# A change to a kernel

A Trainium2 kernel in raw Bass. Each change is traced through the code before it is run; then its result is given, and at the end why.

## The inputs

From the reference program:

~~~python
D_MODEL = 1024
BATCH = 1
SEQ = 1024
DEPTH = 2
GRID_W = 64
CTX_LEN = 256
N_EVEN = (DEPTH + 1) // 2
N_ODD = DEPTH // 2
EPS = 1e-6
ROPE_BASE = 10000.0
BLOCK = 128
F_GROUPS = 4
F_GROUP_DIM = 128
F_WIDTH = F_GROUPS * F_GROUP_DIM
MLA_HEADS = 8
MLA_NOPE = 64
MLA_ROPE = 32
MLA_V = 64
MLA_Q_RANK = 384
MLA_KV_RANK = 256
MLA_WIDTH = MLA_HEADS * MLA_V
MLA_SCALE = 1.0 / math.sqrt(MLA_NOPE + MLA_ROPE)
EVEN_SPLITS = (F_WIDTH, F_WIDTH, MLA_Q_RANK, MLA_KV_RANK, MLA_ROPE, MLA_WIDTH)
EVEN_IN = sum(EVEN_SPLITS)
KV_COL0 = 2 * F_WIDTH + MLA_Q_RANK
KV_COL1 = KV_COL0 + MLA_KV_RANK + MLA_ROPE
EVEN_OUT = F_WIDTH + MLA_WIDTH
GQA_HEADS = 16
GQA_KV_HEADS = 4
GQA_GROUP = GQA_HEADS // GQA_KV_HEADS
GQA_HEAD_DIM = 64
WINDOW = 128
GQA_Q = GQA_HEADS * GQA_HEAD_DIM
GQA_KV = GQA_KV_HEADS * GQA_HEAD_DIM
GQA_WIDTH = GQA_Q
GQA_SCALE = 1.0 / math.sqrt(GQA_HEAD_DIM)
ODD_SPLITS = (GQA_Q, GQA_KV, GQA_KV, GQA_WIDTH)
ODD_IN = sum(ODD_SPLITS)
N_EVEN_2 = (DEPTH + 1) // 2
def setup_inputs(seed=0):
    out = dict(first_inputs(seed))
    for name, value in second_inputs(seed + 1).items():
        if name != "x":
            out[name + "_2"] = value
    return out
def setup_inputs(seed=0):
    import zlib
    import numpy as np
    out = dict(_drawn_inputs(seed))
    spreads = {}
    factors = {'norm_g': 7.305,
     'e_q_norm': 8.0,
     'e_kv_norm': 8.0,
     'o_sink': 8.0,
     'lru_b_a_2': 64.0,
     'lru_b_x_2': 49.539}
    for name, (base, spread) in spreads.items():
        noise = np.random.default_rng([zlib.crc32(name.encode()), seed]).standard_normal(out[name].shape)
        drawn = base * np.exp(spread * noise) if base else spread * noise
        out[name] = __import__('jax').numpy.asarray(drawn.astype(out[name].dtype))
    for name, factor in factors.items():
        out[name] = (out[name] * factor).astype(out[name].dtype)
    return out
~~~

## The kernel

This version passes the check below. Parts that the changes do not touch are left out, as marked.

~~~python
from contextlib import ExitStack
import math
import numpy as np
import concourse.bass as bass
from concourse import mybir
F32 = mybir.dt.float32
F32R = mybir.dt.float32r
BF16 = mybir.dt.bfloat16
U32 = mybir.dt.uint32
ALU = mybir.AluOpType
ACT = mybir.ActivationFunctionType
AX_X = mybir.AxisListType.X
P = 128
D = 1024
KT = D // P
# ... lines 16 to 19 left out
COLS = S + CTX
# ... lines 21 to 121 left out
def build(nc, A, out):
    with ExitStack() as ctx:
# ... lines 124 to 133 left out
        HT = sb("HT", [P, KT * COLS])
# ... lines 135 to 153 left out
        HTv = HT[:, :].rearrange("p (k c) -> p k c", k=KT)
        def work(off, n):
            return WORK[:, off:off + n]
# ... lines 157 to 214 left out
        layer_done = sem("layer_done")
# ... lines 216 to 495 left out
            return 3 if has_tail(p) else 2
        recip_at = {mla: 0, gqa: 2 * NT}
        QAT = work(0, 3840).rearrange("p (k c) -> p k c", k=3)
        KVA = W[:, chunk_at["kvat_held"] % WS, :]
        KVAT = W_R[:, chunk_at["kvat_held"] % WS, 0:2560].rearrange("p (k c) -> p k c", k=2)
        KVAT_LOW = E_HIGH[:, 0:2, :]
        KVN = [KVA[:, 2560:2912], KVA[:, 2912:3264]]
        KPT = work(3840, 1280)
        VM = work(7680, 5120).rearrange("p (t n) -> p t n", t=NT)
        QN = work(12800, 384)
        QT1 = [[WORK_R[:, 13184 + 1024 * n + 512 * m:13696 + 1024 * n + 512 * m].rearrange("p (h c) -> p h c", h=4)
                for m in range(2)] for n in range(2)]
        KVB_HIGH = W_R[:, chunk_at["kvb"] % WS, 2048:4096].rearrange("p (k s c) -> p k s c", k=2, s=2)
        KVB_LOW = E_HIGH[:, 4:6, 0:512]
        KVB_V_LOW = W_R[:, chunk_at["kvb"] % WS, 0:2048].rearrange("p (k h s c) -> p k h s c", k=2, h=MH, s=2)
        K_HIGH = [WORK_R[:, 15360:16640], WORK_R[:, 16640:17920], W_R[:, chunk_at["qb"] % WS, 2304:3584],
                  W_R[:, chunk_at["kt_held"] % WS, 2560:3840]]
        QAN = [work(3840, 384), work(4224, 384)]
        TMP1 = work(17920, 256)
        JUNK1 = [work(4608, 384), KVA[:, 3264:3520]]
        KT1 = HT[:, :].rearrange("p (h c) -> p h c", h=MH)
        KT1R = HT_R[:, :].rearrange("p (h c) -> p h c", h=MH)
        K_SPARE = W_R[:, chunk_at["mla_held"] % WS, 1792:3072]
        SECOND_HIGH = [K_SPARE] + [KT1R[:, i, :] for i in range(3)]
        UT = work(0, 5120).rearrange("p (g c) -> p g c", g=F_G)
        U = UT[:, :, CTX:].rearrange("p g (a c) -> p g a c", a=8)
        FS = work(15360, 2048).rearrange("p (j g c) -> p j g c", j=4, g=F_G)
        Z = [FS[:, 0], U[:, :, 0, :], U[:, :, 5, :], U[:, :, 2, :], U[:, :, 3, :], U[:, :, 1, :], U[:, :, 7, :], FS[:, 1]]
        ZC = [work(17408, 512).rearrange("p (g c) -> p g c", g=F_G), UT[:, :, P:CTX]]
        FP = [work(16384, 1024).rearrange("p (g r c) -> p g r c", g=F_G, r=2), U[:, :, 4::2, :]]
        KT2 = work(0, 5120).rearrange("p (h c) -> p h c", h=GKV)
        VG = work(5120, 2560).rearrange("p (t n) -> p t n", t=NT)
        KN2 = [work(7680, 512), work(8192, 512)]
        QN2 = [work(8704 + 256 * n, 256) for n in range(4)]
        QT2 = [MIXT[:, :, 0:CTX], HTv[:, :, 0:CTX]] + [
            W[:, g_held, 2048 * n:2048 * (n + 1)].rearrange("p (t c) -> p t c", t=NL) for n in range(2)]
        TMP2 = work(17920, 256)
        SUMT = [work(8192, GH), work(8208, GH)]
        VR = [work(0, 512), work(512, 512)]
        RN = [work(1024, 512), work(1536, 512)]
        RT = [work(2048, 512).rearrange("p (a c) -> p a c", a=4), work(2560, 512).rearrange("p (a c) -> p a c", a=4)]
        RSC = [work(3072, 512), work(3584, 512)]
        RST = work(4096, 256).rearrange("p (a c) -> p a c", a=2)
        ON = work(4352, 512)
        TMP3 = work(4864, 512)
        TMP3B = work(5376, 128)
        RKT = work(5504, 256).rearrange("p (a c) -> p a c", a=2)
        SQT = work(0, 4096).rearrange("p (k c) -> p k c", k=4)
        SKT = work(5888, 4096).rearrange("p (k c) -> p k c", k=4)
        SV = work(9984, 4096).rearrange("p (t n) -> p t n", t=NL)
        two = lambda o: HT[:, o:o + 1024].rearrange("p (h c) -> p h c", h=2)
        SE, SSP, SPT = [[two(o + 1024 * n) for n in range(2)] for o in (0, 2048, 4096)]
        SF = [HT[:, 6144 + 512 * n:6656 + 512 * n] for n in range(2)]
        SACC = [[HT[:, 7168 + 512 * (2 * n + g):7680 + 512 * (2 * n + g)] for g in range(2)] for n in range(2)]
        LOWER = HT[:, 9216:9344]
        def stick_chain(a):
            return [(a, g, kb) for kb in range(4) for g in (1, 0)], [(a, 1, kb) for kb in range(4, 8)]
        blocks = []
        for a in range(SH // 2):
            front, back = stick_chain(a)
            if a:
                front = [u for pair in zip(front[:3], tail) for u in pair] + front[3:]
            blocks += front + back[:1]
            tail = back[1:]
        blocks += tail
        decays = [n for n, (_, _, kb) in enumerate(blocks) if kb]
        def cols_of(n):
            _, g, kb = blocks[n]
            return P * max(0, kb - 4 * g)
        def z_at(n):
            o = 512 * (2 + 2 * (n % 3))
            return PS[:, o:o + 1024].rearrange("p (h c) -> p h c", h=2)
        HQ = work(8192, 4096).rearrange("p (t h c) -> p t h c", t=NL, h=HH)
        HB = W[:, held, :].rearrange("p (t h c) -> p t h c", t=NL, h=HH)
        HV = work(0, 4096).rearrange("p (t n) -> p t n", t=NL)
        LXW = S + CONV - 1
        LX = work(12288, LT * LXW).rearrange("p (k c) -> p k c", k=LT)
        XC = work(0, 4096).rearrange("p (k c) -> p k c", k=LT)
        LR = [work(8192, 1024), work(9216, 1024)]
        LTH, LM = work(10240, 1024), work(11264, 1024)
# ... lines 576 to 582 stand in the diff
        HDN, HQN = len(HD), len(HQB)
        def late_and_early(place, start, apart, size):
            hf = size // 2
            whole = place[:, :]
            return bass.AP(whole.tensor, whole.offset + start + hf,
                           [list(whole.ap[0]), [apart - hf, 2], [size, HH * P // size], [1, hf]])
        HAT = [HT[:, 6144:6656], HT[:, 6656:7168]]
        HQI, HKD, HKN = HT[:, 7168:7680], HT[:, 7680:8192], HT[:, 8192:8704]
        HS = HT[:, 8704:9216].rearrange("p (h c) -> p h c", h=HH)
        HON = HT[:, 9216:9728]
        HJ = HT[:, 9728:9856]
        NS = LEVELS + 2
        GW = TABL[:, :].rearrange("p (g c) -> p g c", g=8)
        def heads4(ap, n=4):
            return ap.rearrange("p (h c) -> p h c", h=n)
        block = ctx.enter_context(nc.Block())
        @block.tensor
        def _(pe):
            mm = nc.tensor.matmul
            used = [0]
            def done_with(ins, name):
                assert chunk_at[name] == used[0], name
                used[0] += 1
                return ins.then_inc(w_used, 1)
            def end_chunk(name):
                assert chunk_at[name] == used[0], name
                used[0] += 1
                pe.sem_inc(w_used, 1)
            def finish_unit(ins):
                ins.then_inc(unit_ready, 1)
            def project_t(key, w, f, c0, c1, by, k_rows=KT, src=None, m=P):
                bank = open_unit(pe, key, by)
                src = HTv if src is None else src
                for k in range(k_rows):
                    last = mm(bank[0:m, 0:c1 - c0], w[:, k, f:f + m], src[:, k, c0:c1], start=k == 0, stop=k == k_rows - 1)
                finish_unit(last)
                return last
            def project_n(key, t, w, f0, f1, by, k_rows=KT, src=None):
                bank = open_unit(pe, key, by)
                src = HTv if src is None else src
                for k in range(k_rows):
                    last = mm(bank[:, 0:f1 - f0], src[:, k, t * P:(t + 1) * P], w[:, k, f0:f1], start=k == 0, stop=k == k_rows - 1)
                finish_unit(last)
                return last
            def slab_split(name, k):
                pe.wait_ge(w_low, slabs_before[name] + k // slab_step[name] + 1)
            def three_passes(out, a, b_, k):
                mm(out, a[0], b_[0], start=k == 0, stop=False)
                mm(out, a[1], b_[0], start=False, stop=False)
                return mm(out, a[0], b_[1], start=False, stop=k == KT - 1)
            def h_split(b, i):
                if b == 0:
                    return pe.wait_ge(first_low, 6)
                pe.wait_ge(h_low, h_before[b, i] + len(h_cuts(b, i)))
            def split_t(b, key, name, f, g, by):
                bank = open_unit(pe, key, by)
                c0, c1 = TGL[g]
                h_split(b, c1 // P - 1)
                for k in range(KT):
                    slab_split(name, k)
                    fs = slice(f * P, (f + 1) * P)
                    last = three_passes(bank.rearrange("p (a c) -> p a c", a=2), (high_of(name)[:, k, fs], low_of(name)[:, k, fs]),
                                        (h_part(b, g, k), HTR[:, k, c0:c1].rearrange("p (a c) -> p a c", a=2)), k)
                finish_unit(last)
            def split_n(b, key, i, name, by):
                bank = open_unit(pe, key, by)
                width = high_of(name).shape[2]
                h_split(b, i)
                for k in range(KT):
                    slab_split(name, k)
                    c = i * P
                    last = three_passes(bank[:, 0:width], (h_tile_part(b, i, k), HTR[:, k, c:c + P]),
                                        (high_of(name)[:, k, :], low_of(name)[:, k, :]), k)
                finish_unit(last)
            def first_t(key, name, f, g, by):
                bank = open_unit(pe, key, by)
                c0, c1 = TG[g]
                for k in range(KT):
                    pe.wait_ge(first_low, 2 * g + k // 4 + 1)
                    slab_split(name, k)
# ... lines 663 to 938 left out
            pe.sem_inc(layer_done, 1)
# ... lines 940 to 1048 left out
            pe.sem_inc(layer_done, 1)
# ... lines 1050 to 1061 left out
            def head_pairs_out(tag, t, buf):
                transposes(("rot", tag, t), [buf[:, k * P:(k + 1) * P] for k in range(4)], "dve")
# ... lines 1064 to 1114 left out
            pe.sem_inc(layer_done, 1)
# ... lines 1116 to 1173 left out
            pe.sem_inc(layer_done, 1)
# ... lines 1175 to 1210 left out
            pe.sem_inc(layer_done, 1)
            def hg_level(t, m):
# ... lines 1213 to 1216 left out
                else:
                    pe.wait_ge(dve_to_pe, 8 + t * (LEVELS + 1) + m + 1)
                    i, hf, n = (t * LEVELS + m) % HQN, P >> (m + 1), P // 2
                    k = HK[:, t] if m == LEVELS - 1 else heads4(HKB[i])
                    if m == LEVELS - 1:
                        q = heads4(HQB[i][:, 0:HH * n])
                    else:
                        q = HQB[i].rearrange("p (h n c) -> p h n c", h=HH, c=2 * hf)[:, :, :, hf:2 * hf]
# ... lines 1225 to 1231 left out
            def hg_out(t):
# ... lines 1233 to 1238 left out
                for h in range(HH):
                    last = mm(bank[:, h * P:(h + 1) * P], HAT[t % 2][:, h * P:(h + 1) * P], HV[:, t, h * P:(h + 1) * P],
# ... lines 1241 to 1279 left out
            pe.sem_inc(layer_done, 1)
            boundary(4, "h_out")
        @block.scalar
        def _(act):
# ... lines 1284 to 1361 left out
            def boundary(b, first=None):
                tiles = [i for bb, i in bounds if bb == b]
                if b:
                    act.wait_ge(layer_done, closes[b])
# ... lines 1366 to 1627 left out
            act.wait_ge(layer_done, 3)
# ... lines 1629 to 1737 left out
            for t in range(NL):
                for s in range(NS):
                    n = t * NS + s
                    act.wait_ge(diff_ready, n + 1)
                    d = HD[n % HDN][:, 0:HH * P // 2] if s == LEVELS - 1 else HD[n % HDN]
# ... lines 1743 to 1749 left out
                    if s in (4, 5):
# ... lines 1751 to 1757 left out
                        for r in range(0, P, size):
                            ins = f(heads4(HAT[t % 2])[r:r + hf, :, r + hf:r + size],
# ... lines 1760 to 1767 left out
        def _(dve):
# ... lines 1769 to 2165 left out
            dve.wait_ge(layer_done, 1)
# ... lines 2167 to 2240 left out
            dve.wait_ge(layer_done, 2)
# ... lines 2242 to 2288 left out
            dve.wait_ge(layer_done, 3)
# ... lines 2290 to 2336 left out
            dve.wait_ge(layer_done, 4)
# ... lines 2338 to 2341 left out
            for ct in range(LT):
                v.memset(LX[:, ct, 0:CONV - 1], 0.0)
            for half_n in range(2):
                split_low(h_halves[half_n + 1])
                for g in range(2):
                    if half_n or g:
                        l_x_out(half_n, g)
            v.scalar_tensor_tensor(SM[:, 40:44], lam, -1.0, lam, ALU.mult, ALU.min)
            give(v.tensor_tensor(SM[:, 56:60], lbl, lbl, ALU.subtract))
            from_act()
            v.scalar_tensor_tensor(SM[:, 40:44], lam, 0.0, SM[:, 44:48], ALU.min, ALU.subtract)
            v.tensor_scalar(SM[:, 48:52], SM[:, 40:44], LRU_C, None, ALU.mult)
            v.tensor_scalar(SM[:, 52:56], SM[:, 40:44], -LRU_C, None, ALU.mult)
            v.reciprocal(SM[:, 56:60], SM[:, 60:64])
            v.tensor_tensor(SM[:, 60:64], SM[:, 60:64], SM[:, 56:60], ALU.mult)
            v.tensor_tensor(SM[:, 60:64], SM[:, 60:64], SM[:, 60:64], ALU.subtract)
            give(v.tensor_scalar(SM[:, 68:72], SM[:, 60:64], -1.0, 1.0, ALU.mult, ALU.add))
            from_act()
            split_low("l_gate1")
            for c0, c1 in TGL:
                for q in range(4):
                    landed(dve, ("l_x", q, c0))
            for ct in range(LT):
                cw = [VC[:, VB["conv_w"] + 4 * q + ct:VB["conv_w"] + 4 * q + ct + 1] for q in range(CONV)]
                cb = VC[:, VB["conv_b"] + ct:VB["conv_b"] + ct + 1]
                v.tensor_scalar(XC[:, ct, :], LX[:, ct, 0:S], cw[0], cb, ALU.mult, ALU.add)
                for q in range(1, CONV):
                    ins = v.scalar_tensor_tensor(XC[:, ct, :], LX[:, ct, q:q + S], cw[q], XC[:, ct, :], ALU.mult, ALU.add)
                tell_pe(ins)
            for ct in range(LT):
                a, x, ig = LR[ct % 2], XC[:, ct, :], LX[:, ct, 0:S]
                landed(dve, ("lg", ct, 1, 1))
                from_act()
                v.tensor_tensor(LM, a, a, ALU.mult)
                give(v.scalar_tensor_tensor(LM, LM, 1.0, LTH, ALU.add, ALU.mult))
                v.tensor_tensor(ig, ig, x, ALU.mult)
                from_act()
                v.memset(LM[:, 0:1], 1.0)
                v.tensor_tensor(ig, ig, LM, ALU.mult)
                v.tensor_tensor_scan(x, a, ig, 0.0, ALU.mult, ALU.add)
                m = MIXT[:, 4 + ct, CTX:]
                for c0, _ in TGL:
                    landed(dve, ("l_gate", ct, c0))
                v.tensor_tensor(m, m, x, ALU.mult).then_inc(lru_done, 1)
                split_low(h_halves[ct + 4])
            def by_tiles(name, dst, q, g, c0):
                bank = take(dve, (name, q, c0), "dve")
                v.tensor_copy(dst[:, 4 * g:4 * g + 4, q, :], bank.rearrange("p (t c) -> p t c", t=4)).then_inc(ev["dve"], 1)
            for half_n in range(2):
                for g, (c0, c1) in enumerate(TGL):
                    by_tiles("h_f", HB, 2 * half_n, g, c0)
                split_low(f"h_i{half_n}")
            for c0, c1 in TGL:
                for q in range(4):
                    landed(dve, ("h_f", q, c0))
            for u in range(3 * NL):
                if u == 12:
                    split_low("h_q0")
                if u == 2 * NL:
                    split_low("h_q1")
                if u % 2 == 0:
                    if u < 2 * NL:
                        copy_unit(("hv", u % NL, u // NL), HV[:, u % NL, 256 * (u // NL):256 * (u // NL) + 256], 256)
                    else:
                        g, q = (u // 2) % 2, 2 * ((u - 2 * NL) // 4)
                        by_tiles("h_q", HQ, q, g, TGL[g][0])
                if u >= 4 * HH:
                    continue
                h, r = divmod(u, 4)
                x = HB[:, :, h, :]
                if r == 0:
                    give(v.scalar_tensor_tensor(HA, x, -1.0, x, ALU.mult, ALU.min))
                if r == 2:
                    from_act()
                    v.scalar_tensor_tensor(HA, x, 0.0, HL_, ALU.min, ALU.subtract)
                    give(v.tensor_tensor(HTT, HA, x, ALU.subtract))
                    v.tensor_scalar(HA, HA, SM[:, 72 + h:73 + h], None, ALU.add)
                    for t in range(NL):
                        ins = v.tensor_tensor_scan(HB[:, t, h, :], HA[:, t, :], HA[:, t, :], 0.0, ALU.add, ALU.min)
                    from_act()
# ... lines 2422 to 2429 stand in the diff
                for q in range(4):
                    landed(dve, ("h_q", q, c0))
            masks = TABL[:, :].bitcast(U32).rearrange("p (m c) -> p m c", m=LEVELS + 1)
            def mask_in(t, m):
                bank = take(dve, ("hl", t, m), "dve")
                if m < LEVELS:
                    hf = P >> (m + 1)
                    late = lambda ap: ap.rearrange("p (h n c) -> p h n c", h=HH, c=2 * hf)[:, :, :, hf:2 * hf]
                    mask = masks[:, m, :].rearrange("p (n c) -> p n c", c=2 * hf)[:, :, hf:2 * hf]
# ... lines 2439 to 2444 stand in the diff
                d = HD[(t * NS + s) % HDN]
                dve.wait_ge(decay_ready, t * NS + s + 1)
                q, k = HQ[:, t, :, :], HK[:, t, :, :]
                if s < LEVELS:
                    n = t * LEVELS + s
                    size = P >> s
# ... lines 2451 to 2456 stand in the diff
                    else:
                        tell_pe(v.tensor_tensor(late_and_early(HT, 2048 + 512 * (n % HQN), 2048, size),
                                                late_and_early(WORK, 8192 + 512 * t, 4096, size),
                                                d.rearrange("p (r n c) -> p r n c", r=2, c=hf), ALU.mult))
                elif s == LEVELS:
                    if t:
                        pe_read(dve, ("ho", t - 1))
                    v.tensor_tensor(heads4(HQI), q, heads4(d), ALU.mult)
                    v.tensor_copy(SM[:, 76:80].unsqueeze(2), heads4(d)[:, :, P - 1:P])
                else:
                    tell_pe(v.tensor_tensor(heads4(HKD), k, heads4(d), ALU.mult))
            def normed_out(t):
                from_act()
                v.tensor_tensor(heads4(HON), heads4(HON), SM[:, 64:68].unsqueeze(2).to_broadcast([P, 4, P]), ALU.mult).then_inc(hon_ready, 1)
            def new_state(t):
                bank = take(dve, ("hkv", t), "dve")
                dve.wait_ge(hs_decayed, t + 1)
                v.tensor_tensor(HS, HSD, heads4(bank), ALU.add).then_inc(ev["dve"], 1)
            for t in range(NL):
                decayed(t, 0)
                if t >= 2:
                    into_mix(("rot", "h", t - 2), 0, CTX + (t - 2) * P)
                mask_in(t, LEVELS)
                decayed(t, 1)
                decayed(t, 2)
                for m in range(LEVELS):
                    if m + 3 < NS:
                        decayed(t, m + 3)
                    if m == 1 and t:
                        new_state(t - 1)
                    if m == 2:
                        landed(dve, ("hl", t, 0), ("hl", t, 1))
                    if m >= 2:
                        mask_in(t, m)
                    if m == 5 and t:
                        normed_out(t - 1)
            into_mix(("rot", "h", NL - 2), 0, CTX + (NL - 2) * P)
            normed_out(NL - 1)
            into_mix(("rot", "h", NL - 1), 0, CTX + (NL - 1) * P)
            dve.wait_ge(layer_done, 6)
            boundary(4)
        @block.gpsimd
        def _(pool):
            dma = pool.dma_start
            dma(BASE[:, :], A["t_base"]).then_inc(const_in, 16)
            dma(STAGE, A["t_stage"]).then_inc(const_in, 16)
            dma(SINK[:, :], A["o_sink"].broadcast_to([P, GH])).then_inc(const_in, 16)
            old = {0: None, 1: None, 2: X1, 3: X2, 4: X3}
            new = {1: X1, 2: X2, 3: X3, 4: out}
            def rows_of(b, i, table):
                r = i - NCT if i >= NCT else i
                if b < 2 and table is old:
                    src = A["x"][0] if i >= NCT else A["ctx"][0]
                else:
                    src = out[0] if table is new and b == 4 else table[b][:, :]
                return src[r * P:(r + 1) * P, :]
            def load(n):
                b, i = bounds[n]
                if n >= 2:
                    pool.wait_ge(xn_done, n - 1)
                    if n - 2 in stored:
                        pool.wait_ge(x_out[n % 2], 16 * stored[n - 2])
                dma(XIN[n % 2], rows_of(b, i, old)).then_inc(x_in[n % 2], 16)
            stored = {}
            count = [0, 0]
            for n, (b, i) in enumerate(bounds):
                if b and i >= NCT:
                    count[n % 2] += 1
                    stored[n] = count[n % 2]
            def store(n):
                b, i = bounds[n]
                pool.wait_ge(xn_done, n + 1)
                if n in stored:
                    dma(rows_of(b, i, new), XIN[n % 2]).then_inc(x_out[n % 2], 16)
            def log_decays():
# ... lines 2532 to 2541 stand in the diff
                    if s < LEVELS:
                        size = P >> s
                        hf = size // 2
                        bb = b.rearrange("p h (n c) -> p (h n) c", c=size)
                        late, early = [d[:, 256 * r:256 * r + 256].rearrange("p (n c) -> p n c", c=hf) for r in range(2)]
                        mid = bb[:, :, hf - 1:hf].to_broadcast([P, HH * P // size, hf])
                        if s < LEVELS - 1:
                            sub(early, mid, bb[:, :, 0:hf], ALU.subtract)
                        ins = sub(late, bb[:, :, hf:size], mid, ALU.subtract)
                    elif s == LEVELS:
                        ins = copy(heads4(d), b)
                    else:
                        ins = sub(heads4(d), b[:, :, P - 1:P].to_broadcast([P, HH, P]), b, ALU.subtract)
                    ins.then_inc(diff_ready, 1)
                    if t and s == 5:
                        sub(HSD, HS, SM[:, 76:80].unsqueeze(2).to_broadcast([P, HH, P]), ALU.mult).then_inc(hs_decayed, 1)
            for i in range(NT):
                dma(FIRST_X[i], rows_of(0, i, old)).then_inc(first_x_in[i], 16)
            pe_read(pool, ("f_gate", 0, 0))
            for n, (l, m) in enumerate(late_mods):
                if n:
                    pe_read(pool, ("mod",) + late_mods[n - 1])
                dma(LATE_MOD, rows_by_tile(mod_w[l], 512 * m, 512 * m + 512)).then_inc(mod_in, 16)
            dma(TABL[:, :], A["t_tabs"][0]).then_inc(tab_in, 16)
            pool.sem_inc(stream_out, 1)
            copy = nc.gpsimd.tensor_copy
            pool.wait_ge(k_rope_high, 1)
            for h in range(1, 4):
                copy(K_HIGH[h][64:96, :], K_HIGH[0][64:96, :]).then_inc(k_rope_all, 1)
            for h in range(4, MH):
                copy(KT1[64:96, h, :], KPT[64:96, :]).then_inc(k_rope_all, 1)
            pool.wait_ge(k_rope_low, 1)
            for h in range(1, 4):
                copy(KT1R[64:96, h, :], KT1R[64:96, 0, :]).then_inc(k_rope_all, 1)
            for a in (2, 3):
                for c0, _ in TG:
                    landed(pool, ("kt", a, c0))
            for i in range(4):
                pool.wait_ge(s_ready, mla.base + (half_jobs - 4 + i if i else 1))
                copy(SECOND_HIGH[i][0:M_QK, :], KT1[0:M_QK, 4 + i, :]).then_inc(k_high, 1)
                pool.wait_ge(k_high, i + 1)
                nc.gpsimd.tensor_tensor(KT1R[0:M_QK, 4 + i, :], KT1[0:M_QK, 4 + i, :], SECOND_HIGH[i][0:M_QK, :], ALU.subtract).then_inc(k_low, 1)
            def gqa_rows(t):
                pool.wait_ge(gqa_recip, t + 1)
                if t:
                    pe_read(pool, ("rt", "gqa", t - 1, 1))
                nc.gpsimd.tensor_copy(gqa.RX.rearrange("p a (h c) -> p a h c", h=2),
                                      RECIP.rearrange("p (a h) -> p a h", h=2).unsqueeze(3).to_broadcast([P, GH // 2, 2, 64])).then_inc(recip_ready, 1)
            def o_out_low(s_):
                n, k = divmod(s_, KT)
                name = f"o_out{n}"
                w = weights(pool, name)
                pool.wait_ge(w_high, slabs_before[name] + k + 1)
                nc.gpsimd.tensor_tensor(low_of(name)[:, k, :], w[:, k, :], high_of(name)[:, k, :], ALU.subtract).then_inc(w_low, 1)
            for b in range(1, 5):
                if b == 2:
                    done = 0
                    for t in range(NL):
                        gqa_rows(t)
                        while done < 2 * KT and done <= 4 * t and t:
                            o_out_low(done)
                            done += 1
                ns = [n for n, (bb, _) in enumerate(bounds) if bb == b]
                pool.wait_ge(layer_done, closes[b])
                if b in (1, 2):
                    dma(TABL[:, :], A["t_tabs"][b]).then_inc(tab_in, 16)
                if b >= 2:
                    dst, src = {2: (GB_OF[2][1], A["final_g"].rearrange("(a n) -> a n", a=1)),
                                3: (GB_OF[3][1], A["post_norm_w_2"][0:1, :]), 4: (GB_OF[4][0], A["post_norm_w_2"][1:2, :])}[b]
                    dma(dst, src.broadcast_to([P, D])).then_inc(bcast_in, 16)
                load(ns[0])
                if b == 1:
                    load(ns[1])
                    for j, n in FIRST_DIAG:
                        for q in range(4):
                            m = 16 + 4 * n + q
                            nc.gpsimd.tensor_tensor(FIRST_DIAG[j, n][:, q * P:(q + 1) * P], IDENT, MOD[:, 0, m, j:j + 1].to_broadcast([P, P]),
                                                    ALU.mult).then_inc(first_diag, 1)
                for n in ns:
                    if n + 1 in ns and not (b == 1 and n == ns[0]):
# ... lines 2622 to 2627 left out
                if b == 3:
                    pool.wait_ge(layer_done, 4)
# ... lines 2630 to 2666 left out
~~~

## The check

Each version is built for the chip and then run in the instruction-level simulator with its race detector on. The run must end, and the outputs must be finite and agree with the reference within bounds. A version can fail by a data race, a semaphore race, a deadlock, NaN or inf, wrong values, a read of memory that it has not written, or a refusal by the build. The simulator fills memory that was never written with NaN and refuses most reads of bytes that still belong to an earlier tile.

## Change 1, to the kernel above

~~~diff
--- before.py
+++ after.py
@@ -576,7 +576,7 @@
         HK = work(12288, 4096).rearrange("p (t h c) -> p t h c", t=NL, h=HH)
         HA, HTT = [work(8192 + 1024 * n, 1024).rearrange("p (t c) -> p t c", t=NL) for n in range(2)]
         HL_ = work(16400, 1024).rearrange("p (t c) -> p t c", t=NL)
-        HD = [HT[:, 512 * n:512 * n + 512] for n in range(4)] + [work(16400 + 512 * n, 512) for n in range(3)]
+        HD = [work(16400 + 512 * n, 512) for n in range(3)] + [HT[:, 512 * n:512 * n + 512] for n in range(4)]
         HQB = [HT[:, 2048 + 512 * n:2560 + 512 * n] for n in range(4)]
         HKB = [HT[:, 4096 + 512 * n:4608 + 512 * n] for n in range(4)]
         HSD = work(4096, 512).rearrange("p (h c) -> p h c", h=HH)
@@ -2422,8 +2422,6 @@
                     if h == HH - 1:
                         ins.then_inc(logs_ready, 1)
             dve.wait_ge(layer_done, 5)
-            for buf in HAT + HQB + HKB:
-                v.memset(buf, 0.0)
             tell_pe(v.memset(HS, 0.0))
             dve.wait_ge(tab_in, 64)
             for g, (c0, c1) in enumerate(TGL):
@@ -2439,6 +2437,8 @@
                     v.copy_predicated(late(HAT[t % 2]), mask.unsqueeze(1).to_broadcast([P, HH, P // (2 * hf), hf]),
                                       bank[:, 0:HH * P // 2].rearrange("p (h n c) -> p h n c", h=HH, c=hf)).then_inc(ev["dve"], 1)
                     return
+                if t < 2:
+                    v.memset(HAT[t], 0.0)
                 v.copy_predicated(heads4(HAT[t % 2]), masks[:, m, :].unsqueeze(1).to_broadcast([P, HH, P]),
                                   heads4(bank)).then_inc(ev["dve"], 1)
             def decayed(t, s):
@@ -2451,6 +2451,8 @@
                     hf = size // 2
                     if n >= HQN:
                         pe_read(dve, ("hl",) + divmod(n - HQN, LEVELS))
+                    if n < HQN:
+                        v.memset(HKB[n], 0.0)
                     if s == LEVELS - 1:
                         tell_pe(v.tensor_tensor(HQB[n % HQN][:, 0:HH * hf * P // size].rearrange("p (h c) -> p h c", h=HH),
                                                 q[:, :, 1::2], heads4(d[:, 0:HH * P // 2]), ALU.mult))
@@ -2532,10 +2534,11 @@
                 order = InOrder(pool, pool_step)
                 sub, copy = order.op(nc.gpsimd.tensor_tensor), order.op(nc.gpsimd.tensor_copy)
                 pool.wait_ge(logs_ready, 1)
-                pool.wait_ge(layer_done, 5)
                 for n in range(NL * NS):
                     t, s = divmod(n, NS)
                     d, b = HD[n % HDN], HB[:, t, :, :]
+                    if n == 3:
+                        pool.wait_ge(layer_done, 5)
                     if n >= HDN:
                         pt, ps = divmod(n - HDN, NS)
                         pool.wait_ge(dve_to_pe, 8 + pt * (LEVELS + 1) + min(ps, LEVELS) + 1)
~~~

### Trace

1. Hunks in order.
 - `HD` is reordered: slots 0-2 become WORK 16400/16912/17424 (512 wide) and slots 3-6 become HT 0..2047. `HDN` stays 7.
 - The 10 initial memsets (`HAT`, `HQB`, `HKB`) go; `memset(HS)` with its `tell_pe` stays.
 - `mask_in(t, LEVELS)` gains `memset(HAT[t])` for t < 2.
 - `decayed` gains `memset(HKB[n])` for n < 4.
 - In `log_decays`, `layer_done >= 5` moves from before the loop to n == 3.

2. Constants. TABL is viewed as 8 groups of 128 (`GW`) and as `LEVELS + 1` masks, so LEVELS = 7 and NS = 9. Tells per t are 7 for s < 7 plus one at s = 8, total 8, matching `8 + t * (LEVELS + 1)`. No `tell_pe` is added or removed; the retained HS memset keeps the base at 8.

3. Can Pool write WORK slots 0-2 before layer_done 5? `HL_` is 16400..17423. Its last DVE read is `scalar_tensor_tensor(HA, x, 0.0, HL_...)` at u = 14 (h = 3, r = 2), ahead of the `logs_ready` increment for h == HH-1. Pool waits `logs_ready`. `LX` ends at 12288 + 4*1027 = 16396, `HK` at 16384, `LM` at 12288: all below 16400. Slot 2 ends at 17936; `TMP2` (17920) belongs to the earlier GQA phase. No printed layer-5 user of 17424..17935 exists, though some declarations are left out.

4. Do the HT slots keep their guard? n = 0, 1, 2 use WORK; n = 3 uses HT 0..511, and `if n == 3: pool.wait_ge(layer_done, 5)` runs before it. ACT touches slot 3 only after `diff_ready >= 4`, which follows that wait. n = 4..6 follow on the same queue, and n = 7 returns to WORK slot 0. The boundary index 3 equals the number of WORK slots, so it closes exactly.

5. Slot reuse. At n = 7, pt, ps = 0, 0 and the wait is 8+0+0+1 = 9, the tell of `decayed(0, 0)`. At n = 14, ps = 7: the wait is 16, the s = 8 tell, which follows the s = 7 reads of d. At the last, n = 71, n-7 = 64 = (7, 1): the wait is 8+56+1+1 = 66. All depend on `n - 7` alone, so the relocation changes nothing. No cycle arises: PE reaches layer_done 5 without needing n = 3.

6. Does anything read unwritten `HQB`? `late_and_early` starts at 2048 + 512i + hf. Row r = 0 is the late half of HQB; r = 1 lands at 4096 + 512i, the early half of HKB. For m < 6 PE takes q as `[:, :, :, hf:2 * hf]`, exactly the late halves just written. For m = 6 it reads `HQB[i][:, 0:HH * n]` = 256 columns, and DVE writes 4*1*64 = 256. The HQB memset has no printed reader depending on it.

7. `HKB` is read whole, so its late halves need finite bytes. n = 0, 1, 2, 3 at t = 0 clear slots 0..3 just before the first write of each; s is 0..3, none the special s = 6. At n = 4 (size 8) slot 0 still has level 0 values in late positions, finite. They make extra output rows of the product, which the mask drops. n = 6 reads `HK`, not HKB. The tell is on the multiply after the memset.

8. `HAT`: t = 0 clears HT 6144..6655 and t = 1 clears 6656..7167, both after DVE passed `layer_done >= 5`. At t = 0 mask_in(0, 7) is called before mask_in(0, 2..6), so DVE loses no level. At t = 2 the unselected positions stay zero from t = 0. PE's `hg_out(t)` needs the later masks, so it reads after the clear.

9. Could ACT's level 0/1 copies into HAT (`s in (4, 5)`) land before the new memset? `decayed(0, 0)` tells PE before the memset, so that tell alone does not order it. The diagonal `copy_predicated(heads4(HAT[t % 2]), ...)` already has an output pattern over the whole buffer, overlapping ACT's blocks, so ACT's write needs ordering after that instruction, and the memset sits directly in front of it. The wait is in lines 1751-1757, left out; the overlap is no new pair if the detector judges by access pattern.

10. Same-engine neighbours: memset then `copy_predicated`, and memset then multiply, write the same bytes. The Trainium skill's Vector page warns that the drain is not a data fence. All go through `v`, as does the pair `v.memset(LM[:, 0:1], 1.0)` then `v.tensor_tensor(ig, ig, LM, ...)`; the definition of `v` is left out. The operands are fp32 SBUF memsets, legal on VectorE.

11. Weighing: the slot order matches the moved wait, unwritten HQB halves are never read, and HKB and HAT are cleared before use. The riskiest new access is `memset(HAT[t])` against ACT's block copies, leaning on the order the whole-buffer `copy_predicated` needs; second is WORK 17424..17935 before layer_done 5. A data race is the remaining alternative. The forecast is a pass.

Verdict before the run: it passes the check (chance of passing: 76 in 100).

### Result

The version passed the check. It also gave the right result on a Trainium2 chip.

## Why change 1 passed

A near version read memory that it had not written, or went out of bounds:

~~~text
RuntimeError: Attempt to read data for sbuf tensor HT (id: 10) accessed memory that's potentially conflicting with
  - HT_R (line 131, 
~~~

From that version to this one:

~~~diff
--- before.py
+++ after.py
@@ -2423,6 +2423,4 @@
                         ins.then_inc(logs_ready, 1)
             dve.wait_ge(layer_done, 5)
-            for buf in HAT:
-                v.memset(buf, 0.0)
             tell_pe(v.memset(HS, 0.0))
             dve.wait_ge(tab_in, 64)
@@ -2440,4 +2438,6 @@
                                       bank[:, 0:HH * P // 2].rearrange("p (h n c) -> p h n c", h=HH, c=hf)).then_inc(ev["dve"], 1)
                     return
+                if t < 2:
+                    v.memset(HAT[t], 0.0)
                 v.copy_predicated(heads4(HAT[t % 2]), masks[:, m, :].unsqueeze(1).to_broadcast([P, HH, P]),
                                   heads4(bank)).then_inc(ev["dve"], 1)
@@ -2452,4 +2452,6 @@
                     if n >= HQN:
                         pe_read(dve, ("hl",) + divmod(n - HQN, LEVELS))
+                    if n < HQN:
+                        v.memset(HKB[n], 0.0)
                     if s == LEVELS - 1:
                         tell_pe(v.tensor_tensor(HQB[n % HQN][:, 0:HH * hf * P // size].rearrange("p (h c) -> p h c", h=HH),
~~~

The easiest place to break is the half of each `HKB` slot that the split writes leave alone. `late_and_early` writes the late half of `HQB` and only the early half of `HKB`, yet PE takes `k = ... heads4(HKB[i])`, the whole 512 columns. The removed up-front loop used to clear them. Now `if n < HQN:` `v.memset(HKB[n], 0.0)` does so for n = 0 to 3, before the `tell_pe` that lets PE read the slot. Later levels find zeros or earlier finite products there. `HQB` needs no clear, since PE takes only `hf:2 * hf` or the packed 256 columns.

`HAT` was cleared in both forms of the code. The difference that adds coverage is the `HKB` memset. Without it, those bytes were last written under the name `HT_R`, and the read through `HT` was refused. The message does not name the reader; likely the level matmul on `HKB`.

The deciding rule comes from the message: bytes read through `HT` must not last belong to `HT_R`.

The `HD` swap holds because exactly three slots lie in WORK, and `if n == 3:` waits for `layer_done` 5 before the first HT slot.

The trace in hindsight. The forecast was right. Step 7 decided it: PE reads `HKB` whole, and slots 0 to 3 are cleared before their first tell. Step 6 correctly cleared `HQB` of the same need.

The recount agrees: waits 9, 16 and 66, `LX` ending at 16396, WORK slots ending at 17936, and three slots before the guarded n = 3.

Step 9 rested on left-out ACT lines, and step 3 partly on left-out declarations. The pass settles for the checker both the order of ACT's blocks against `memset(HAT[t])` and the early use of 17424 to 17935. Step 10 rested on the left-out definition of `v`; the result leaves no refusal there. The chip run gave the right result too.

To carry over. When an up-front clear of a reused buffer is dropped or moved, compare the columns each producer writes with the columns the matmul reads, and require a write under the name being read for the rest before the first signal to the reader.
